# A change to a kernel

A Trainium2 kernel in raw Bass. Each change is traced through the code before it is run; then its result is given, and at the end why.

## The inputs

From the reference program:

~~~python
D_MODEL = 1024
BATCH = 1
SEQ = 512
DEPTH = 2
CHUNK = 64
HEAD_DIM = 64
GROUP_WIDTH = D_MODEL // 4
N_HEADS = GROUP_WIDTH // HEAD_DIM
ROPE_THETA = 10000.0
NEG_INF = -1e30
A_PREV_CHUNKS = 8
REL_CLIP = 128
MLA_NOPE_DIM = HEAD_DIM
MLA_ROPE_DIM = HEAD_DIM // 2
MLA_V_DIM = HEAD_DIM
MLA_Q_RANK = 192
MLA_KV_RANK = 128
Q_BLOCK = 128
SWA_WINDOW = 128
SWA_PREV_CHUNKS = SWA_WINDOW // CHUNK
SWA_KV_HEADS = 2
MEM_LEN = 256
MEM_HEADS = 4
SPLIT_WIDTHS = (
    GROUP_WIDTH, GROUP_WIDTH, GROUP_WIDTH, GROUP_WIDTH,
    MLA_Q_RANK, MLA_KV_RANK, MLA_ROPE_DIM, GROUP_WIDTH,
    GROUP_WIDTH, SWA_KV_HEADS * HEAD_DIM, SWA_KV_HEADS * HEAD_DIM, GROUP_WIDTH,
    GROUP_WIDTH, GROUP_WIDTH,
)
PROJ_WIDTH = sum(SPLIT_WIDTHS)
MIX_WIDTH = D_MODEL
FOURIER_WIDTH = MIX_WIDTH // 2
N_HEADS_2 = (MIX_WIDTH - FOURIER_WIDTH) // HEAD_DIM
N_KV_HEADS = 2
KV_GROUP = N_HEADS_2 // N_KV_HEADS
WINDOW = 128
BLOCK = 128
D_FF = 2816
CONV_WIDTH = 3
EPS = 1e-6
def setup_inputs(seed=0):
    out = dict(first_inputs(seed))
    for name, value in second_inputs(seed + 1).items():
        if name != "x":
            out[name + "_2"] = value
    return out
def setup_inputs(seed=0):
    import zlib
    import numpy as np
    out = dict(_drawn_inputs(seed))
    spreads = {}
    factors = {'rel_bias': 5.623,
     'mla_q_norm': 8.0,
     'w_uq': 2.736,
     'mla_kv_norm': 8.0,
     'swa_sinks': 8.0,
     'norm1_2': 3.302,
     'b_fourier_2': 3.193,
     'q_norm_2': 7.105,
     'k_norm_2': 7.786,
     'sink_2': 8.0,
     'g_fourier_out_2': 6.106,
     'g_attn_out_2': 5.27,
     'norm2_2': 5.481,
     'conv_b_2': 5.363}
    for name, (base, spread) in spreads.items():
        noise = np.random.default_rng([zlib.crc32(name.encode()), seed]).standard_normal(out[name].shape)
        drawn = base * np.exp(spread * noise) if base else spread * noise
        out[name] = __import__('jax').numpy.asarray(drawn.astype(out[name].dtype))
    for name, factor in factors.items():
        out[name] = (out[name] * factor).astype(out[name].dtype)
    return out
~~~

## The kernel

This version passes the check below. Parts that the changes do not touch are left out, as marked.

~~~python
from contextlib import ExitStack
import numpy as np
import concourse.bass as bass
from concourse import mybir
ALU = mybir.AluOpType
ACT = mybir.ActivationFunctionType
AX = mybir.AxisListType
F32 = mybir.dt.float32
F32R = mybir.dt.float32r
I32 = mybir.dt.int32
P = 128
DEPTH = 2
TOK = 512
DM = 1024
KD = DM // P
TT = TOK // P
HD = 64
# ... lines 18 to 30 left out
RING = 4
PIECES = 8
SCALE_B = float((HD + HD // 2) ** -0.5)
# ... lines 34 to 92 left out
def ring_plan():
    plan, uses, at, places = {}, [0] * 8, [0], [0]
    def take(*names, banks=range(RING)):
        for name in names:
            b = banks[at[0] % len(banks)]
            take_on(b, name)
            at[0] += 1
# ... lines 100 to 122 left out
    for l in range(DEPTH):
        for s in range(2):
            take(*[("w", l, t) for t in W_IN_TILES[2 * s:2 * s + 2]])
            if l == 0:
                take(*[(("mk", "mv")[s], l, t) for t in range(2)])
        take(*[("w", l, t) for t in W_IN_TILES[4:AHEAD]], ("tv", l, "av0"), ("tv", l, "av1"))
        interleave(pairs_block1(l), b1_units(l), 1)
        take(*[("wout", l, t) for t in range(KD)])
        ahead = l + 1 < DEPTH
        take(*[("mk", l + 1, 0)] * ahead, ("mean", l), ("mean_bc", l), *[("mk", l + 1, 1), ("mv", l + 1, 0)] * ahead, ("var", l), ("ln_bc", l),
             *[("mv", l + 1, 1)] * ahead)
    for l in range(DEPTH):
        take(("q", l, 0), ("q", l, 1))
        take_on(4, ("ms", 2 * l))
# ... lines 137 to 143 stand in the diff
        for h, (f0, nf) in enumerate(HALVES):
            for f in range(f0, f0 + nf):
                take(("gate", l, f))
                if f == 1:
                    take_on(5, ("inv_bc", 2 * l + 1))
                take(("val", l, f))
                if f == 0:
                    take_on(4, ("ms", 2 * l + 1))
            take(*[("down", l, h, t) for t in range(KD)])
# ... lines 153 to 189 left out
def build(nc, dram, out):
# ... lines 191 to 193 left out
    with ctx:
        base = -(-nc.sbuf_base // 64) * 64
        at = [base]
        def place(name, shape, dt, offset=None):
            size = int(np.prod(shape[1:])) * 4
            where = at[0] if offset is None else offset
            if offset is None:
                at[0] += -(-size // 32) * 32
            return nc.alloc_sbuf_tensor_at(name, shape, dt, offset=where)
# ... lines 203 to 206 left out
        xh = place("xh", [P, KD, TOK], F32R)
        xl = place("xl", [P, KD, TOK], F32R)
        g = place("g", [P, KD, TOK], F32)
        probs = place("probs", [P, 3, TOK], F32)
        probs_t = place("probs_t", [P, 2, TOK], F32)
        tmp = place("tmp", [P, 4, TOK], F32)
# ... lines 213 to 219 stand in the diff
        sin64 = place("sin64", [P, TOK], F32)
        cos32 = place("cos32", [P, TOK], F32)
        sin32 = place("sin32", [P, TOK], F32)
        vec = place("vec", [P, n_vec], F32)
        convw = place("convw", [P, DEPTH, FT, 8], F32)
        neg_max = place("neg_max", [P, 2, 8], F32)
# ... lines 226 to 230 left out
        rtok = place("rtok", [P, 8], F32)
        one_row = place("one_row", [P, 2], F32)
        union = at[0]
        km = place("km", [P, 2, MEM], F32, union)
        vm = place("vm", [P, 2, MEM], F32, union + 2048)
        o1 = [union + 4096]
        def place1(name, shape, dt=F32):
            t = place(name, shape, dt, o1[0])
            o1[0] += int(np.prod(shape[1:])) * 4
            return t
        qa, ka, va = place1("qa", [P, 2, TOK]), place1("ka", [P, 2, TOK]), place1("va", [P, TT, 256])
        qb, kb, vb = place1("qb", [P, 4, TOK]), place1("kb", [P, 4, TOK]), place1("vb", [P, TT, 256])
        qc, kc, vc = place1("qc", [P, 2, TOK]), place1("kc", [P, TOK]), place1("vc", [P, TT, P])
        qm = place1("qm", [P, 2, TOK])
        raw = place1("raw", [P, 3, TOK])
        at_b = union + 4096 + (2 * 2 * TOK + TT * 256 + 4 * TOK) * 4
# ... lines 247 to 249 left out
        lat_h = place("lat_h", [P, 3, TOK], F32R, union + 4096)
        lat_l = place("lat_l", [P, 3, TOK], F32R, union + 4096 + 3 * TOK * 4)
        o1[0] = union
        mix_h = place("mix_h", [P, KD, TOK], F32R, union)
        mix_l = place("mix_l", [P, KD, TOK], F32R, union + 16384)
        u_h, u_l = place1("u_h", [P, TT, TOK], F32R), place1("u_l", [P, TT, TOK], F32R)
        a_h, a_l = place1("a_h", [P, 4, SEQF], F32R), place1("a_l", [P, 4, SEQF], F32R)
        pq_h = place("pq_h", [P, 5, SEQF], F32R, union)
        pq_l = place("pq_l", [P, 5, SEQF], F32R, union + 5 * SEQF * 4 + 24)
        y_sq = place("y_sq", [P, 4, TOK], F32, union + 4 * TT * TOK * 2)
        act_h = place("act_h", [P, 12, TOK], F32R, union)
        act_l = place("act_l", [P, 12, TOK], F32R, union + 12 * TOK * 4)
        q2, k2, v2 = place1("q2", [P, 4, TOK]), place1("k2", [P, TOK]), place1("v2", [P, TT, P])
        eo = place1("eo", [P, 2, 3, P])
# ... lines 264 to 269 stand in the diff
            return (probs[:, 0, :], probs[:, 1, :], probs[:, 2, :], w_fold[:, 0:TOK], w_fold[:, TOK:2 * TOK])[t]
        def V(name, k=0, n=1, rows=slice(0, P)):
            c0 = vec_cols[name][0] + k
            return vec[rows, c0:c0 + n]
        banks = [ctx.enter_context(nc.psum_tensor(f"ring{i}", [P, 512], F32)) for i in range(RING)]
        s_bank = [ctx.enter_context(nc.psum_tensor(f"scores{i}", [P, 512], F32)) for i in range(2)]
        o_bank = [ctx.enter_context(nc.psum_tensor(f"outs{i}", [P, 512], F32)) for i in range(2)]
        banks += s_bank + o_bank
        sems = {}
        def S(name):
            if name not in sems:
                sems[name] = ctx.enter_context(nc.semaphore(name))
            return sems[name]
        class Chain:
            def __init__(self, eng, name):
                self.eng, self.sem, self.n, self.i, self.per = eng, S(name), 0, None, 0
            def step(self, ins):
                self.n += 1
                ins.then_inc(self.sem, 1)
                self.eng.wait_ge(self.sem, self.n if self.i is None else self.i * self.per + self.n)
# ... lines 290 to 295 left out
        def bank(name):
            return banks[ring[name][1]]
        def wait_full(eng, name, i=None, per=0):
            v = ring[name][0] + 1
            eng.wait_ge(S("ring_full"), v if i is None else i * per + v)
        def freed(name):
            return S(f"ring_freed{ring[name][1]}")
        def wait_taken(eng, name, i=None, per=0):
            v = ring[name][2] + 1
            eng.wait_ge(freed(name), v if i is None else i * per + v)
# ... lines 306 to 351 left out
        def _(sp):
            def load(slot, chunk, row, use, width, kind, reuse, by_act, pieces):
                if reuse:
                    sp.wait_ge(S("w_split"), chunk(-1))
                sp.dma_start(w_stage[:, slot, 0:width], dram[kind][row]).then_inc(S(f"w_landed{slot}"), 16)
                if not reuse and slot == 0:
                    sp.dma_start(mem_f[:, :, :], dram["mem"]).then_inc(S("mem_loaded"), 16)
                elif not reuse:
                    load_constants()
# ... lines 361 to 367 stand in the diff
                sp.dma_start(bias_r[:, :, :], bass.AP(dram["relb"].tensor, 1, [[1, P], [BIAS_ROW, 4], [1, TOK]])).then_inc(S("bias_loaded"), 16)
            stream_loop(sp, load)
        @block.gpsimd
        def _(pool):
            pool.wait_ge(S("one_row_set"), 1)
            def split(slot, chunk, row, use, width, kind, reuse, by_act, pieces):
                if not by_act:
# ... lines 375 to 377 left out
                    for n in range(pieces):
                        cols = slice(n * width // pieces, (n + 1) * width // pieces)
                        ins = nc.gpsimd.tensor_tensor(w_hi[:, slot, cols], w_stage[:, slot, cols],
                                                      one_row[:, 0:1].to_broadcast([P, width // pieces]), ALU.mult)
                    ins.then_inc(S("w_hi_done"), 1)
# ... lines 383 to 385 left out
                if by_act == "fold":
                    source, width = w_fold, 2 * FOLD_COLS
                    pool.wait_ge(S(f"w_landed{slot}"), use(0) * 16 + 16)
                    for n in range(pieces):
# ... lines 390 to 392 left out
                        ins = nc.gpsimd.tensor_tensor(w_fold[:, mirrored if 2 * n >= pieces else cols], w_stage[:, slot, cols],
                                                      w_stage[:, slot, mirrored], ALU.subtract if 2 * n >= pieces else ALU.add)
                    ins.then_inc(S("w_folded"), 1)
# ... lines 396 to 398 left out
                for n in range(pieces):
                    cols = slice(n * width // pieces, (n + 1) * width // pieces)
                    ins = nc.gpsimd.tensor_tensor(w_lo[:, slot, cols], source[:, cols], w_hi[:, slot, cols].bitcast(F32), ALU.subtract)
                ins.then_inc(S("w_split"), 1)
            stream_loop(pool, split)
        @block.tensor
        def _(pe):
# ... lines 406 to 409 left out
            def mm(o, lhs, rhs, start, stop, last=False):
                ins = nc.tensor.matmul(o, lhs, rhs, start=start, stop=stop, skip_group_check=True)
                if last:
                    ins.then_inc(S("ring_full"), 1)
                elif used[0]:
                    ins.then_inc(S("w_used"), 1)
                    used[0] = False
                return ins
# ... lines 418 to 421 left out
            def acquire(name, i=None, per=0):
                v = ring[name][2]
                if v > 0:
                    pe.wait_ge(freed(name), v if i is None else i * per + v)
                return bank(name)
            def wtile(arr, slot, k, t):
                return arr[:, slot, k * 256 + t * P:k * 256 + t * P + P]
            def proj(name, slot, t, i=None, per=0, ready=None, halves=False):
                o = acquire(name, i, per)
# ... lines 431 to 439 left out
            def attention(pairs, l, block, between):
                N = len(pairs)
                for t in range(N + 2):
                    if t < N:
# ... lines 444 to 446 left out
                        for it in pairs[t]:
                            nc.tensor.matmul(acquire(("S", it["n"]))[:, 0:it["nb"] * P], q_of(it), k_of(it, l),
                                             start=True, stop=True, skip_group_check=True).then_inc(S("scores_ready"), 1)
                    if t >= 2:
# ... lines 451 to 458 left out
                        for j in range(it["nb"]):
                            for it in pair:
                                lo = 64 * it["par"]
                                ins = nc.tensor.matmul(o_bank[it["o"] % 2][lo:lo + 64, it["qt"] * P:it["qt"] * P + P], v_of(it, l, j),
                                                       probs_t[:, it["par"], j * P:j * P + P], start=(j == 0), stop=(j == it["nb"] - 1),
                                                       skip_group_check=True)
                                if j == it["nb"] - 1:
                                    ins.then_inc(S("pv_done"), 1)
                    if 1 <= t <= N:
                        for it in pairs[t - 1]:
                            pe.wait_ge(S("exp_done"), it["n"] + 1)
                            o = acquire(("T", it["n"]))
                            for j in range(it["nb"]):
                                ins = nc.tensor.transpose(o[:, j * P:j * P + P], probs[:, it["n"] % 3, j * P:j * P + P], ident[:, :])
                            ins.then_inc(S("ring_full"), 1)
# ... lines 474 to 477 left out
            def spread_heads(o):
                pe.wait_ge(S("inv_ready"), o + 1)
                b = acquire(("bc", o))
                for qt in range(TT):
                    for par in range(2):
                        c = 4 * par + qt
                        ins = nc.tensor.matmul(b[64 * par:64 * par + 64, qt * P:qt * P + P], row_inv[:, o % 2, c:c + 1].to_broadcast([P, HD]),
                                               ident[:, :], start=True, stop=True, skip_group_check=True)
                ins.then_inc(S("ring_full"), 1)
            def operands_ready(it, l):
                if it["branch"] == "W":
                    wait_taken(pe, ("k_bc", l))
                    wait_taken(pe, ("tv2", l))
# ... lines 491 to 503 left out
            def mean(name, col, tiles, ready, first=True, last=True):
                o = acquire(name) if first else bank(name)
                for k, x in enumerate(tiles):
                    ready(k)
                    rows = x.shape[0]
                    for t in range(TT):
                        ins = nc.tensor.matmul(o[:, col + t:col + t + 1], x[:, t * P:t * P + P], ones[0:rows, 0:1],
                                               start=(first and k == 0 and t == 0), stop=(k == len(tiles) - 1), skip_group_check=True)
                if last:
                    ins.then_inc(S("ring_full"), 1)
            def spread(name, r, col):
                o = acquire(name)
                for t in range(TT):
                    ins = nc.tensor.transpose(o[:, t * P:t * P + P], r[:, col + t:col + t + 1].to_broadcast([P, P]), ident[:, :])
                ins.then_inc(S("ring_full"), 1)
            def after(name, first):
                return lambda k: pe.wait_ge(S(name), first + k + 1)
            def transpose_all(name, source, x):
                wait_taken(pe, source)
                o = acquire(name)
                for j in range(TT):
                    ins = nc.tensor.transpose(o[:, j * P:j * P + P], x[:, j * P:j * P + P], ident[:, :])
                ins.then_inc(S("ring_full"), 1)
            def later_projections(l, c0):
                def tile(name, parts, c, w):
                    o = acquire(("w", l, name))
# ... lines 530 to 550 left out
                spread(("lat_q", l), rtok, 0)
                spread(("lat_kv", l), rtok, 4)
# ... lines 553 to 560 left out
                for h in range(4):
                    o = acquire(("uk", l, h))
# ... lines 563 to 568 left out
                for t in range(TT):
                    o = acquire(("uv", l, t))
# ... lines 571 to 575 left out
                for h in range(4):
                    o = acquire(("uq", l, h))
# ... lines 578 to 585 left out
            def u_tile(l, c, t, ch, halves=False):
                o = acquire(("u", l, t, ch))
# ... lines 588 to 593 left out
            def fourier(l, c0):
# ... lines 595 to 603 left out
                def sequence_transform(cs, i, last=True):
                    pe.wait_ge(S("u_split"), 2 * TT * l + TT * (i + 1))
                    o = acquire(("A", l, cs, i))
# ... lines 607 to 624 left out
                for i in range(2):
                    o = acquire(("pq", l, i))
# ... lines 627 to 632 left out
                for i in range(3):
                    m = P if i < 2 else 1
                    o = acquire(("pq", l, 2 + i))
# ... lines 636 to 645 left out
                for ot in range(4):
                    o = acquire(("yP", l, ot))
# ... lines 648 to 653 left out
                    o = acquire(("yQ", l, ot))
# ... lines 655 to 658 left out
            def memory(l, half, t):
# ... lines 660 to 663 left out
                o = acquire((("mk", "mv")[half], l, t))
# ... lines 665 to 672 left out
            for l in range(DEPTH):
# ... lines 674 to 678 left out
                        proj(("w", l, W_IN_TILES[2 * s + t]), c % 2, t, ready=KD * l if s + t == 0 else None, halves=c + t == 0)
                    if l == 0:
                        for t in range(2):
                            memory(l, s, t)
                c0 = b1_chunk(l, 2) - 2
                with pe.Fori(0, AHEAD // 4 - 1) as i:
                    for s in range(2, 4):
# ... lines 686 to 692 stand in the diff
                c = c0 + 13
                with pe.Fori(0, 2) as i:
                    for s in range(2):
                        begin_chunk(i * 2 + (c + s))
                        for t in range(2):
                            o = acquire(("wout", l, 2 * s + t), i, 1)
# ... lines 699 to 714 left out
                spread(("ln_bc", l), rtok, 0)
                if ahead:
                    memory(l + 1, 1, 1)
            for l in range(DEPTH):
                c0 = b2_chunk(l, 0)
                for t in range(4):
# ... lines 721 to 726 left out
                    if t == 2:
                        pe.wait_ge(S("norm_inv"), 2 * l + 1)
                        spread(("inv_bc", 2 * l), rtok, 0)
                c = c0 + 2
                begin_chunk(c)
                proj(("k", l), c % 2, 0)
                proj(("v", l), c % 2, 1)
                wait_taken(pe, ("v", l))
                o = acquire(("tv2", l))
                for j in range(TT):
                    ins = nc.tensor.transpose(o[:, j * P:j * P + P], tmp[:, 3, j * P:j * P + P], ident[:, :])
# ... lines 738 to 752 stand in the diff
                o = acquire(("k_bc", l))
                for j in range(TT):
                    for h in range(2):
                        ins = nc.tensor.matmul(o[h * HD:h * HD + HD, j * P:j * P + P], head_inv[:, 4, j, h:h + 1].to_broadcast([P, HD]),
                                               ident[:, :], start=True, stop=True, skip_group_check=True)
                ins.then_inc(S("ring_full"), 1)
# ... lines 759 to 762 left out
                spread(("yf_bc", l), rtok, 0)
                spread(("ya_bc", l), rtok, 4)
                c = c0 + 8
                with pe.Fori(0, 2) as i:
                    for s in range(2):
                        begin_chunk(i * 2 + (c + s))
                        for t in range(2):
                            name = ("wo", l, 2 * s + t)
                            o = acquire(name, i, 1)
# ... lines 772 to 777 left out
                for h, (f0, nf) in enumerate(HALVES):
                    first = 0
                    if h == 0:
# ... lines 781 to 788 left out
                        spread(("inv_bc", 2 * l + 1), rtok, 0)
# ... lines 790 to 798 left out
                    with pe.Fori(0, 2) as i:
                        for s in range(4):
                            begin_chunk(i * 4 + (c + s))
                            o = acquire(("down", l, h, s), i, 1)
# ... lines 803 to 810 left out
        def _(act):
            A = nc.scalar.activation
            chain = Chain(act, "act_chain")
            def load(dst, src, name):
                act.dma_start(dst, src).then_inc(S(name), 16)
            for k in range(0, KD, 2):
                load(xt[:, k:k + 2, :], dram["x"][:, k:k + 2, :], f"x_loaded{k // 2}")
            def swap_halves(dst, src, rows, half, name):
                for first in range(rows.start, rows.stop, 2 * half):
                    for a, b in ((first, first + half), (first + half, first)):
                        act.dma_start(dst[a:a + half], src[b:b + half]).then_inc(S(name), 16)
            def load_bias(l):
                load(bias_r[:, :, :], bass.AP(dram["relb"].tensor, l * 4 * BIAS_ROW + 1, [[1, P], [BIAS_ROW, 4], [1, TOK]]), "bias_loaded")
            def round_chunk(c, width=SLOT, half=None, folded=None):
# ... lines 825 to 833 left out
                ins = A(w_hi[:, c % 2, first:last], source[:, first:last], ACT.Copy)
                if half != 0:
                    ins.then_inc(S("w_hi_done"), 1)
# ... lines 837 to 859 left out
            def attention(pairs, l, block, take_sums, after_out, between):
                N = len(pairs)
                for t in range(N + 4):
# ... lines 863 to 867 left out
                    if t < N:
                        for it in pairs[t]:
# ... lines 870 to 873 left out
                            A(probs[:, n % 3, 0:w], bank(("S", n))[:, 0:w], ACT.Exp, bias=per_row(neg_max, it),
# ... lines 875 to 888 left out
            def evac(name, dst, func=ACT.Copy, rows=slice(0, P), cols=slice(0, TOK), **kw):
                wait_full(act, name)
                A(dst, bank(name)[rows, cols], func, **kw).then_inc(freed(name), 1)
            for l in range(DEPTH):
                def w(t):
                    return ("w", l, t)
                for t in range(2):
                    evac(w(f"aq{t}"), qa[:, t, :], scale=0.125)
# ... lines 897 to 901 left out
                for t in range(2):
                    evac(w(f"ak{t}"), ka[:, t, :])
                round_chunk(b1_chunk(l, 1) + 2)
                if l == 0:
                    for t in range(2):
                        take_memory(l, 1, t)
                    round_chunk(mem_chunk(0, 1) + 2)
                for t in range(2):
                    evac(w(f"av{t}"), qb[:, t, :])
# ... lines 911 to 917 stand in the diff
                round_chunk(b1_chunk(l, 3) + 2)
                for t in range(2):
                    evac(w(f"mq{t}"), qm[:, t, :], scale=0.125)
                round_chunk(b1_chunk(l, 4) + 2)
                for t in range(2):
                    evac(w(f"mg{t}"), g[:, 6 + t, :], ACT.Silu)
                def token_major(name, dst):
                    wait_full(act, name)
                    A(dst, bank(name)[:, :].rearrange("p (j c) -> p j c", j=TT), ACT.Copy).then_inc(freed(name), 1)
                for t in range(2):
                    token_major(("tv", l, f"av{t}"), va[:, :, t * P:t * P + P])
                def later_projections():
# ... lines 930 to 938 left out
                    for n, k, name, rows, sq_rows in ((3, 2, "bkv", P, P), (7, 0, "bq0", P, P), (11, 1, "bq1", 96, 64)):
# ... lines 940 to 943 left out
                        chain.step(A(raw[0:rows, k, :], bank(w(name))[0:rows, :], ACT.Copy))
                        A(tmp[0:sq_rows, k, :], bank(w(name))[0:sq_rows, :], ACT.Square).then_inc(freed(w(name)), 1)
                    yield from until(15)
                    evac(w("ck"), kc[:, :])
# ... lines 948 to 950 left out
                    chain.step(A(stat[:, 0:4], bank(("lat_ms", l))[:, 0:4], ACT.Sqrt, bias=V("eps6"), scale=1024.0 / 192))
                    evac(("lat_ms", l), stat[:, 4:8], ACT.Sqrt, cols=slice(4, 8), bias=V("eps6"), scale=1024.0 / 128)
# ... lines 953 to 958 left out
                    evac(w("cq0"), qc[:, 0, :], scale=0.125)
# ... lines 960 to 968 left out
                    evac(w("cq1"), qc[:, 1, :], scale=0.125)
# ... lines 970 to 976 left out
                    evac(w("cv"), qb[:, 2, :])
                    for n in range(2):
                        yield from until(30 + n)
                        round_chunk(b1_chunk(l, 11), half=n)
                        for h in (2 * n, 2 * n + 1):
                            evac(("uk", l, h), kb[0:64, h, :], rows=slice(0, 64))
                    yield from until(32)
                    token_major(("tv", l, "cv"), vc[:, :, :])
                    for n in range(2):
                        yield from until(33 + n)
                        for t in (2 * n, 2 * n + 1):
                            evac(("uv", l, t), vb[:, t, :], cols=slice(0, 256))
                    for n in range(2):
                        yield from until(35 + n)
                        for h in (2 * n, 2 * n + 1):
                            evac(("uq", l, h), qb[0:96, h, :], rows=slice(0, 96), scale=SCALE_B)
# ... lines 993 to 999 left out
                    evac(w("cg0"), g[:, 4, :])
                    yield from until(44)
                    evac(w("cg1"), g[:, 5, :], ACT.Silu)
# ... lines 1003 to 1005 left out
                    for t in range(2):
                        yield from until(52 + 8 * t)
                        evac(w(f"bg{t}"), g[:, 2 + t, :], ACT.Silu)
# ... lines 1009 to 1013 left out
                if ahead:
                    load(mem_f[:, :, :], dram["mem"], "mem_loaded")
# ... lines 1016 to 1019 left out
                    split_memory(l + 1)
                round_chunk(b1_chunk(l, 16))
                if ahead:
                    for half in range(2):
                        round_chunk(mem_chunk(l + 1, half))
                    take_memory(l + 1, 0, 0)
                else:
# ... lines 1027 to 1032 stand in the diff
                if ahead:
                    take_memory(l + 1, 0, 1)
                    round_chunk(b1_chunk(l + 1, 0))
                    take_memory(l + 1, 1, 0)
                evac(("var", l), stat[:, 4:8], ACT.Sqrt, cols=slice(0, 4), bias=V("eps5"))
                for k in range(KD):
                    act.wait_ge(S("ln_scaled"), KD * l + k + 1)
                    chain.step(A(xt[:, k, :], xt[:, k, :], ACT.Identity, bias=V(("lnb", l), k)))
# ... lines 1041 to 1050 left out
            for l in range(DEPTH):
# ... lines 1052 to 1055 left out
                for t in range(5):
                    name = ("q", l, t) if t < 4 else ("k", l)
                    wait_full(act, name)
                    A(head_sq(t), bank(name)[:, :], ACT.Square).then_inc(S("head_sq"), 1)
                    if t in (1, 3):
                        round_chunk(b2_chunk(l, 2 + t // 2))
                        for n in (t - 1, t):
                            wait_taken(act, ("q", l, n))
                        swap_halves(g[:, t - 1:t + 1, :], q2[:, t - 1:t + 1, :], slice(0, P), 32, f"q_swapped{t // 2}")
                wait_taken(act, ("k", l))
                swap_halves(g[:, 4, :], k2[:, :], slice(0, P), 32, "k_swapped")
# ... lines 1067 to 1072 stand in the diff
                def u_side(n):
                    name = ("u", l, n % TT, n // TT)
                    wait_full(act, name)
                    A(eo[:, n % 2, 0, :], bank(name)[:, P:2 * P], ACT.Copy, scale=rtok[:, n % TT:n % TT + 1]).then_inc(S("u_side"), 1)
                def parts(tile, n):
                    return tile[:, n % TT, :].rearrange("p (s c) -> p s c", s=2)[:, :, n // TT * P:n // TT * P + P]
                def u_hi(n):
# ... lines 1080 to 1131 left out
                def take_sums(it):
                    evac(("bc", it["o"]), g[:, 4 + it["tile"], :])
# ... lines 1134 to 1199 left out
        def _(dve):
            v = nc.vector
            chain = Chain(dve, "dve_chain")
            step = chain.step
# ... lines 1204 to 1230 left out
            for l in range(DEPTH):
                step(v.tensor_scalar(neg_sink[:, l, 0:4], V(("sinkc", l), 0, 4), -1.0, None, ALU.mult))
                step(v.tensor_scalar(neg_sink[:, l, 4:12], V(("sink2", l), 0, 8), -1.0, None, ALU.mult))
            step(v.tensor_copy(tmp[:, 0, :], pos_i[:, :]))
            for n, inv in enumerate(("invf64", "invf32")):
                ang, turns, r = g[:, 2 * n, :], tmp[:, 2, :], g[:, 2 * n, :]
                step(v.tensor_scalar(ang, tmp[:, 0, :], V(inv), None, ALU.mult))
                step(v.tensor_scalar(turns, ang, float(1 / TWO_PI), magic, ALU.mult, ALU.add))
                step(v.tensor_scalar(turns, turns, magic, None, ALU.subtract))
                for c in (c1, c2, c3):
                    step(v.scalar_tensor_tensor(out=r, in0=turns, scalar=-c, in1=r, op0=ALU.mult, op1=ALU.add))
                rc = g[:, 2 * n + 1, :]
                step(v.tensor_scalar(rc, r, float(np.pi / 2), None, ALU.add))
                step(v.tensor_scalar(turns, rc, float(np.pi), -TWO_PI, ALU.is_gt, ALU.mult))
# ... lines 1245 to 1251 stand in the diff
            def rope(swapped, x, rows, cosine, sine, outs, sem):
                v.tensor_tensor(swapped, swapped, sine[rows, :], ALU.mult).then_inc(S("sine_part"), 1)
                sines_done[0] += 1
                step(v.tensor_tensor(x, x, cosine[rows, :], ALU.mult))
                dve.wait_ge(S("sine_part"), sines_done[0])
                for dst in outs:
                    v.tensor_tensor(dst, x, swapped, ALU.add).then_inc(S(sem), 1)
# ... lines 1259 to 1286 left out
            def mask_and_max(it, l):
# ... lines 1288 to 1302 left out
                return v.tensor_tensor_reduce(out=blocks, in0=blocks, in1=masks[:, 5 + m0:5 + m0 + nb, :],
                                              scale=head_inv[:, it["pair"], it["qt"], it["par"]:it["par"] + 1],
                                              scalar=neg_sink[:, l, 4 + h:5 + h], op0=ALU.add, op1=ALU.min, accum_out=top)
            sinks = [0]
            def row_sums(pair):
# ... lines 1308 to 1310 left out
                if it["sink"]:
                    sinks[0] += 2
                    dve.wait_ge(S("sink_exp"), sinks[0])
                    step(v.tensor_tensor(sums, sums, sink_exp[:, :], ALU.add))
# ... lines 1315 to 1325 left out
            def x_lo(k, gain=None):
                dve.wait_ge(S("x_hi"), KD * x_stage[0] + k + 1)
                if gain is None:
                    ins = v.tensor_tensor(xl[:, k, :], xt[:, k, :], xh[:, k, :].bitcast(F32), ALU.subtract)
                else:
                    ins = v.scalar_tensor_tensor(out=xl[:, k, :], in0=xt[:, k, :], scalar=V(gain, k), in1=xh[:, k, :].bitcast(F32),
                                                 op0=ALU.mult, op1=ALU.subtract)
                ins.then_inc(S("x_split"), 1)
                if k == KD - 1:
                    x_stage[0] += 1
            for l in range(DEPTH):
                dve.wait_ge(S("bias_loaded"), 16 * (l + 1))
                for h in range(4):
                    step(v.tensor_tensor(bias_r[:, h, P - 1::-1], bias_r[:, h, P - 1::-1], masks[:, 1, :], ALU.add))
                full = slice(0, P)
                rr = slice(64, 96)
                def later_projections():
# ... lines 1343 to 1349 left out
                    v.reciprocal(rtok[:, :], stat[:, :]).then_inc(S("lat_inv"), 1)
# ... lines 1351 to 1353 left out
                    v.scalar_tensor_tensor(out=raw[:, 0, :], in0=raw[:, 0, :], scalar=V(("gq", l)), in1=bank(name)[:, :],
                                           op0=ALU.mult, op1=ALU.mult).then_inc(S("lat_normed"), 1)
                    v.scalar_tensor_tensor(out=raw[0:64, 1, :], in0=raw[0:64, 1, :], scalar=V(("gq", l), 1, 1, slice(0, 64)),
                                           in1=bank(name)[0:64, :], op0=ALU.mult, op1=ALU.mult).then_inc(S("lat_normed"), 1)
# ... lines 1358 to 1361 left out
                    v.scalar_tensor_tensor(out=raw[:, 2, :], in0=raw[:, 2, :], scalar=V(("gkv", l)), in1=bank(name)[:, :],
                                           op0=ALU.mult, op1=ALU.mult).then_inc(S("lat_normed"), 1)
# ... lines 1364 to 1367 left out
                    rope(tmp[:, 3, :], kc[:, :], full, cos64, sin64, [kc[:, :]], "rope_done")
# ... lines 1369 to 1377 left out
                    rope(tmp[:, 0, :], qc[:, 0, :], full, cos64, sin64, [qc[:, 0, :]], "rope_done")
                    yield from until(32)
                    dve.wait_ge(S("cq1_swapped"), 64 * (l + 1))
                    rope(tmp[:, 1, :], qc[:, 1, :], full, cos64, sin64, [qc[:, 1, :]], "rope_done")
# ... lines 1382 to 1389 left out
                def scale_gate(it):
# ... lines 1391 to 1400 left out
                    v.tensor_tensor(g[:, tile, :], bank(name)[:, :], g[:, tile, :], ALU.mult).then_inc(freed(name), 1)
                def gate_pair(it, part):
                    n, tile = it["o"] % 8, it["tile"]
                    if part == 0:
                        wait_taken(dve, ("bc", it["o"]))
                        dve.wait_ge(S("pv_done"), it["n"] + 1)
                        v.tensor_tensor(g[:, tile, :], o_bank[it["o"] % 2][:, :], g[:, tile, :], ALU.mult).then_inc(S("out_taken"), 1)
# ... lines 1408 to 1415 left out
                for k in range(KD):
                    wait_full(dve, ("wout", l, k))
                    v.scalar_tensor_tensor(out=xt[:, k, :], in0=xt[:, k, :], scalar=ALPHA, in1=bank(("wout", l, k))[:, :], op0=ALU.mult,
# ... lines 1419 to 1426 left out
                step(v.tensor_copy(stat[:, 0:4], bank(("mean", l))[:, 0:4]))
# ... lines 1428 to 1439 left out
                v.reciprocal(rtok[:, 0:4], stat[:, 4:8]).then_inc(S("ln_inv"), 1)
                wait_full(dve, ("ln_bc", l))
                for k in range(KD):
                    v.scalar_tensor_tensor(out=xt[:, k, :], in0=xt[:, k, :], scalar=V(("lng", l), k), in1=bank(("ln_bc", l))[:, :],
                                           op0=ALU.mult, op1=ALU.mult).then_inc(S("ln_scaled"), 1)
# ... lines 1445 to 1453 left out
            for l in range(DEPTH):
                def norm_inv(n):
                    wait_taken(dve, ("ms", n))
                    v.reciprocal(rtok[:, 0:4], stat[:, 0:4]).then_inc(S("norm_inv"), 1)
# ... lines 1458 to 1466 left out
                def branch_norm(k):
                    bc = ("yf_bc" if k < 4 else "ya_bc", l)
                    wait_full(dve, bc)
                    v.scalar_tensor_tensor(out=g[:, k, :], in0=g[:, k, :], scalar=V(("gf" if k < 4 else "ga", l), k % 4), in1=bank(bc)[:, :],
                                           op0=ALU.mult, op1=ALU.mult).then_inc(S("mix_normed"), 1)
                def mix_lo(k):
# ... lines 1473 to 1479 stand in the diff
                    v.scalar_tensor_tensor(out=q2[:, t, :] if t < 4 else k2[:, :], in0=bank(name)[:, :], scalar=V(("qn" if t < 4 else "kn", l)),
                                           in1=tmp[:, 0, :], op0=ALU.mult, op1=ALU.mult).then_inc(freed(name), 1)
                def rotated(t):
                    dve.wait_ge(S(f"q_swapped{t // 2}" if t < 4 else "k_swapped"), 64 * (l + 1))
                    x = q2[:, t, :] if t < 4 else k2[:, :]
                    rope(g[:, t, :], x, full, cos64, sin64, [x], "rope2_done")
# ... lines 1486 to 1488 left out
                rotated(1)
                scaled(3)
                scaled(4)
                rotated(2)
                rotated(3)
                name = ("v", l)
# ... lines 1495 to 1505 stand in the diff
                dve.wait_ge(S("head_std"), l + 1)
                step(v.reciprocal(head_inv[:, :, :, :], head_inv[:, :, :, :]))
                v.tensor_scalar(head_inv[:, 0:4, :, :], head_inv[:, 0:4, :, :], -1.0, None, ALU.mult).then_inc(S("head_inv"), 1)
                dve.wait_ge(S("rope2_done"), 5 * l + 5)
                name = ("k_bc", l)
                wait_full(dve, name)
                v.tensor_tensor(k2[:, :], k2[:, :], bank(name)[:, :], ALU.mult).then_inc(freed(name), 1)
                def u_fold(n):
                    name, t = ("u", l, n % TT, n // TT), n % TT
                    dve.wait_ge(S("u_side"), 2 * TT * l + n + 1)
                    for part, op in ((1, ALU.add), (2, ALU.subtract)):
                        ins = v.scalar_tensor_tensor(out=eo[:, n % 2, part, :], in0=bank(name)[:, 0:P], scalar=rtok[:, t:t + 1],
                                                     in1=eo[:, n % 2, 0, :], op0=ALU.mult, op1=op)
                    ins.then_inc(freed(name), 1)
# ... lines 1520 to 1562 left out
                def take_pair(it, part):
                    k = it["tile"]
                    if part == 0:
                        wait_taken(dve, ("bc", it["o"]))
                        dve.wait_ge(S("pv_done"), it["n"] + 1)
                        v.tensor_tensor(g[:, 4 + k, :], o_bank[it["o"] % 2][:, :], g[:, 4 + k, :], ALU.mult).then_inc(S("out_taken"), 1)
# ... lines 1569 to 1572 left out
                v.reciprocal(rtok[:, :], stat[:, :]).then_inc(S("mix_inv"), 1)
# ... lines 1574 to 1594 left out
                for h, (f0, nf) in enumerate(HALVES):
                    def glu(i, first):
                        for s in range(2):
                            f = FT * l + f0 + first + s
                            for kind, c in (("gate", 0), ("val", 1)):
                                name = (kind, l, f0 + first + s)
                                wait_full(dve, name, i, 4)
                                v.tensor_tensor(bank(name)[:, :], bank(name)[:, :], tmp[:, 0, :], ALU.mult).then_inc(S("normed"), 1)
                            for kind, c in (("gate", 0), ("val", 1)):
# ... lines 1604 to 1606 left out
                                step(v.scalar_tensor_tensor(out=cc[:, 1:TOK], in0=hh[:, 0:TOK - 1], scalar=convw[:, l, i * 2 + (f0 + first + s), 4 * c:4 * c + 1],
                                                            in1=cc[:, 1:TOK], op0=ALU.mult, op1=ALU.add))
                                v.scalar_tensor_tensor(out=cc[:, 0:TOK - 1], in0=hh[:, 1:TOK], scalar=convw[:, l, i * 2 + (f0 + first + s), 4 * c + 2:4 * c + 3],
                                                       in1=cc[:, 0:TOK - 1], op0=ALU.mult, op1=ALU.add).then_inc(freed(name), 1)
                            wait_taken(dve, ("val", l, f0 + first + s), i, 1)
                            dve.wait_ge(S("silu_done"), i * 2 + (f + 1))
                            v.tensor_tensor(o_bank[s][:, :], o_bank[s][:, :], g[:, 4 * s + 3, :], ALU.mult).then_inc(S("prod_done"), 1)
# ... lines 1614 to 1636 left out
def padded(a):
    a = a.reshape(P, -1)
    return np.concatenate([a, np.zeros((P, SLOT - a.shape[1]), np.float32)], 1)
def head_cols(heads, first=0):
    return np.concatenate([np.arange(first + h * HD, first + h * HD + HD) for h in heads])
def half_sign(n):
    return np.where(np.arange(P)[:, None] // n % 2 == 0, -1.0, 1.0).astype(np.float32)
def layouts(i):
# ... lines 1645 to 1650 left out
    for l in range(DEPTH):
# ... lines 1652 to 1660 left out
        cols["bq1"] = np.concatenate([w[:, 1152:1216], w[:, 1344:1376], zero((DM, 32), np.float32)], 1)
        cols["bkv"], cols["ck"], cols["cv"] = w[:, 1216:1344], w[:, 1888:2016], w[:, 2016:2144]
        ukv = x["w_ukv"][l].reshape(P, 4, 2, HD).transpose(0, 2, 1, 3).reshape(P, 512)
# ... lines 1664 to 1666 left out
        for k in range(CHUNK_BG + 1):
            if k == CHUNK_CV:
                mixed.append(padded(tiles_of(cols["cv"])))
            elif k == CHUNK_U:
                mixed.append(padded(np.concatenate([uq[:P], np.concatenate([uq[P:], zero((64, 384), np.float32)], 0), ukv], 1)))
# ... lines 1672 to 1683 left out
    seq = np.concatenate([cosm[:, :SEQF], sinm[:, :SEQF]], 1).astype(np.float32)
    mirror = (TOK - np.arange(FOLDED)) % TOK
    mirror[0] = FOLDED
    def halved(t, axis):
        a, b = np.take(t, [0], axis), np.take(t, [FOLDED], axis)
        middle = np.take(t, np.arange(1, FOLDED), axis)
        return np.concatenate([(a + b) / 2, middle, (a - b) / 2], axis)
    cos_t = halved(halved(cosm[:FOLDED + 1, :FOLDED + 1] / TOK, 0), 1)
    by_rows = lambda t: tiles_of(np.pad(t, ((0, 0), (0, t.shape[1] % 2)))).reshape(P, -1)
    edge = np.zeros((P, SEQF))
    edge[0, :FOLDED + 1] = cos_t[FOLDED]
    channel = np.concatenate([by_rows(cos_t[:FOLDED]), by_rows(sinm[:FOLDED, :FOLDED] / TOK), edge], 1).astype(np.float32)
# ... lines 1696 to 1713 left out
    for n, (f0, nf) in enumerate(HALVES):
        f[f"down{n}"] = np.ascontiguousarray(down[:, f0:f0 + nf].transpose(0, 3, 2, 1, 4)).reshape(DEPTH * KD, P, nf * P)
    f["x"] = tiles_of(x["x"][0].T)
    f["mem"] = tiles_of(x["mem"][0].T)
    f["pos"] = x["positions"]
    rb = x["rel_bias"]
# ... lines 1720 to 1726 stand in the diff
    none = np.zeros((P, P))
    f["masks"] = np.stack([prev, diag, none, none, none, np.where(ki < qi, NEG, 0.0), none, np.where(ki > qi, NEG, 0.0)], 1).astype(np.float32)
    inv64 = (10000.0 ** (-np.arange(0, 64, 2) / 64)).astype(np.float32)
    inv32 = (10000.0 ** (-np.arange(0, 32, 2) / 32)).astype(np.float32)
    inv64b = (np.float32(1.0) / (10000.0 ** (np.arange(0, 64, 2) / 64)).astype(np.float32)).astype(np.float32)
    ang = (np.arange(TOK, dtype=np.float32)[None, :] * inv64b[:, None]).astype(np.float32)
    f["cos_w"] = np.tile(np.cos(ang.astype(np.float64)).astype(np.float32), (4, 1))
    f["sin_w"] = np.tile(np.sin(ang.astype(np.float64)).astype(np.float32), (4, 1)) * half_sign(32)
    cols, n = vector_columns()
    vec = zero((P, n), np.float32)
# ... lines 1737 to 1744 left out
    for l in range(DEPTH):
        put(("gq", l), by_tile(np.concatenate([x["mla_q_norm"][l], zero(64, np.float32)])))
# ... lines 1747 to 1762 left out
def kernel(**inputs):
# ... lines 1764 to 1767 left out
    dram = {k: nc.dram_tensor(f"in_{k}", a.shape, mybir.dt.from_np(a.dtype), kind="ExternalInput").ap() for k, a in arrays.items()}
    out = nc.dram_tensor("out_t", (KD, P, TOK), F32, kind="ExternalOutput").ap()
    build(nc, dram, out)
# ... lines 1771 to 1773 left out
~~~

## The check

Each version is built for the chip and then run in the instruction-level simulator with its race detector on. The run must end, and the outputs must be finite and agree with the reference within bounds. A version can fail by a data race, a semaphore race, a deadlock, NaN or inf, wrong values, a read of memory that it has not written, or a refusal by the build. The simulator fills memory that was never written with NaN and refuses most reads of bytes that still belong to an earlier tile.

## Change 1, to the kernel above

~~~diff
--- before.py
+++ after.py
@@ -137,7 +137,7 @@
         take(("q", l, 2))
         take_on(5, ("inv_bc", 2 * l))
         take(("q", l, 3), ("k", l), ("v", l))
-        take(("tv2", l), ("hms", l), ("u", l, 0, 0), ("u", l, 1, 0), ("k_bc", l))
+        take(("tv2", l), ("hms", l), ("u", l, 0, 0), ("hmt", l), ("u", l, 1, 0), ("k_bc", l))
         interleave(pairs_block2(l), fourier_units(l), 2)
         take(("mix_ms", l), ("yf_bc", l), ("ya_bc", l))
         take(*[("wo", l, t) for t in range(KD)])
@@ -213,7 +213,6 @@
         pos_i = place("pos_i", [P, TOK], I32, at[0] - 4 * TOK * 4)
         ident = place("ident", [P, P], F32)
         ones = place("ones", [P, 1], F32)
-        head_ones = place("head_ones", [P, 2], F32)
         masks = place("masks", [P, 8, P], F32)
         bias_r = place("bias_r", [P, 4, TOK], F32)
         cos64 = place("cos64", [P, TOK], F32)
@@ -264,6 +263,7 @@
         w_fold = place1("w_fold", [P, 2 * FOLD_COLS])
         head_inv = place1("head_inv", [P, 5, TT, 2])
         yp = place1("yp", [P, 2, SEQF])
+        head_ones = place("head_ones", [P, 40], F32, union + 25 * TOK * 4)
         y_squares = [y_sq[:, k, :] for k in range(4)]
         ya_squares = [tmp[:, 1, :], tmp[:, 2, :], tmp[:, 3, :], probs[:, 0, :]]
         def head_sq(t):
@@ -361,7 +361,7 @@
             def load_constants():
                 sp.dma_start(vec[:, :], dram["vec"]).then_inc(S("vec_loaded"), 16)
                 sp.dma_start(pos_i[:, :], bass.AP(dram["pos"].tensor, 0, [[0, P], [1, TOK]])).then_inc(S("pos_loaded"), 16)
-                for dst, key in ((ident, "ident"), (ones, "ones"), (head_ones, "head_ones")):
+                for dst, key in ((ident, "ident"), (ones, "ones")):
                     sp.dma_start(dst[:, :], dram[key]).then_inc(S("const_loaded"), 16)
                 sp.dma_start(masks[:, :, :], dram["masks"]).then_inc(S("const_loaded"), 16)
                 sp.dma_start(convw[:, :, :, :], dram["convw"]).then_inc(S("const_loaded"), 16)
@@ -686,7 +686,7 @@
                         begin_chunk(i * 2 + (c0 + s))
                         for t in range(2):
                             proj(("w", l, W_IN_TILES[2 * s + t]), (c0 + s) % 2, t, i, 1)
-                pe.wait_ge(S("const_loaded"), 16 * 5)
+                pe.wait_ge(S("const_loaded"), 16 * 4)
                 for t in range(2):
                     transpose_all(("tv", l, f"av{t}"), ("w", l, f"av{t}"), qb[:, t, :])
                 attention(PAIRS[l], l, 1, later_projections(l, c0))
@@ -738,15 +738,22 @@
                 ins.then_inc(S("ring_full"), 1)
                 o = acquire(("hms", l))
                 pe.wait_ge(S("head_sq"), 5 * (l + 1))
-                for t in range(5):
-                    x = head_sq(t)
+                pe.wait_ge(S("tables_loaded"), 48)
+                for t in (0, 1, 2, 3, 4):
+                    g0 = 32 * (t % 4)
+                    ins = nc.tensor.matmul(o[g0:g0 + 32, :], head_ones[:, 2:34] if t < 4 else head_ones[:, 0:32], head_sq(t),
+                                           start=(t < 4), stop=(t > 0), skip_group_check=True)
+                ins.then_inc(S("ring_full"), 1)
+                def head_columns():
+                    wait_taken(pe, ("hms", l))
+                    o = acquire(("hmt", l))
                     for j in range(TT):
-                        ins = nc.tensor.matmul(o[:, 8 * t + 2 * j:8 * t + 2 * j + 2], x[:, j * P:j * P + P], head_ones[:, :],
-                                               start=(t == 0 and j == 0), stop=True, skip_group_check=True)
-                ins.then_inc(S("ring_full"), 1)
+                        ins = nc.tensor.transpose(o[:, j * P:j * P + P], probs[:, 0, j * P:j * P + P], ident[:, :])
+                    ins.then_inc(S("ring_full"), 1)
                 begin_chunk(c0 + 3)
                 for _ in u_tile(l, c0 + 3, 0, 0):
                     pass
+                head_columns()
                 for _ in u_tile(l, c0 + 3, 1, 0):
                     pass
                 pe.wait_ge(S("head_inv"), l + 1)
@@ -911,7 +918,7 @@
                 round_chunk(b1_chunk(l, 2) + 2)
                 if l == 0:
                     act.wait_ge(S("vec_loaded"), 16)
-                    act.wait_ge(S("const_loaded"), 16 * 5)
+                    act.wait_ge(S("const_loaded"), 16 * 4)
                     rotary_tables()
                 for t in range(2):
                     evac(w(f"ag{t}"), g[:, t, :], ACT.Silu)
@@ -1027,6 +1034,7 @@
                     act.wait_ge(S("rope_done"), 11 * DEPTH)
                     load(cos64[:, :], dram["cos_w"], "tables_loaded")
                     load(sin64[:, :], dram["sin_w"], "tables_loaded")
+                    load(head_ones[:, :], dram["head_ones"], "tables_loaded")
                 for k in range(KD):
                     act.wait_ge(S("centred"), KD * l + k + 1)
                     A(g[:, k, :], xt[:, k, :], ACT.Square).then_inc(S("centred_sq"), 1)
@@ -1067,6 +1075,7 @@
                 name = ("tv2", l)
                 wait_full(act, name)
                 A(v2[:, :, :], bank(name)[:, :].rearrange("p (j c) -> p j c", j=TT), ACT.Copy).then_inc(freed(name), 1)
+                evac(("hms", l), probs[:, 0, :])
                 act.wait_ge(S("head_ms"), l + 1)
                 chain.step(A(head_inv[:, 0:4, :, :], head_inv[:, 0:4, :, :], ACT.Sqrt, bias=V("eps6x64"), scale=64.0))
                 A(head_inv[:, 4, :, :], head_inv[:, 4, :, :], ACT.Sqrt, bias=V("eps6")).then_inc(S("head_std"), 1)
@@ -1245,7 +1254,7 @@
                 step(v.tensor_tensor(rc, rc, turns, ALU.add))
                 v.tensor_scalar(rc, rc, lim, -lim, ALU.min, ALU.max).then_inc(S("angles"), 1)
                 v.tensor_scalar(r, r, lim, -lim, ALU.min, ALU.max).then_inc(S("angles"), 1)
-            dve.wait_ge(S("const_loaded"), 16 * 5)
+            dve.wait_ge(S("const_loaded"), 16 * 4)
             dve.wait_ge(S("sines"), 4)
             dve.wait_ge(S("one_row_set"), 1)
             sines_done = [0]
@@ -1473,7 +1482,7 @@
                     dve.wait_ge(S("mix_hi"), KD * (DEPTH + l) + k + 1)
                     v.tensor_tensor(mix_l[:, k, :], g[:, k, :], mix_h[:, k, :].bitcast(F32), ALU.subtract).then_inc(S("mix_split"), 1)
                 norm_inv(2 * l)
-                dve.wait_ge(S("tables_loaded"), 32)
+                dve.wait_ge(S("tables_loaded"), 48)
                 def scaled(t):
                     name = ("q", l, t) if t < 4 else ("k", l)
                     dve.wait_ge(S("head_sq"), 5 * l + t + 1)
@@ -1495,11 +1504,13 @@
                 wait_full(dve, name)
                 v.tensor_tensor(tmp[:, 3, :], bank(name)[:, :], tmp[:, 0, :], ALU.mult).then_inc(freed(name), 1)
                 rotated(4)
-                name = ("hms", l)
+                name = ("hmt", l)
+                step(v.tensor_tensor(rtok[:, 4:8], rtok[:, 0:4], rtok[:, 0:4], ALU.mult))
                 wait_full(dve, name)
-                step(v.tensor_tensor(rtok[:, 4:8], rtok[:, 0:4], rtok[:, 0:4], ALU.mult))
-                inv2 = rtok[:, 4:8].unsqueeze(1).unsqueeze(3).to_broadcast([P, 5, TT, 2])
-                v.tensor_tensor(head_inv[:, :, :, :], bank(name)[:, 0:40].rearrange("p (t j h) -> p t j h", t=5, j=TT), inv2,
+                cells = bank(name)[:, :].rearrange("p (j t c) -> p t j c", j=TT, t=4)
+                step(v.tensor_tensor(head_inv[:, 0:4, :, :], cells[:, :, :, 0:2],
+                                     rtok[:, 4:8].unsqueeze(1).unsqueeze(3).to_broadcast([P, 4, TT, 2]), ALU.mult))
+                v.tensor_tensor(head_inv[:, 4, :, :], cells[:, 0, :, 2:4], rtok[:, 4:8].unsqueeze(2).to_broadcast([P, TT, 2]),
                                 ALU.mult).then_inc(freed(name), 1)
                 wait_taken(dve, name)
                 dve.sem_inc(S("head_ms"), 1)
@@ -1720,7 +1731,7 @@
     f["relb"] = np.ascontiguousarray(np.pad(rb, ((0, 0), (0, 0), (0, BIAS_ROW - rb.shape[2])), mode="edge"))
     f["ident"] = np.eye(P, dtype=np.float32)
     f["ones"] = np.full((P, 1), 1.0 / DM, np.float32)
-    f["head_ones"] = np.kron(np.eye(2), np.full((HD, 1), 1.0 / HD)).astype(np.float32)
+    f["head_ones"] = np.pad(np.kron(np.eye(2), np.full((HD, 1), 1.0 / HD)), ((0, 0), (2, 36))).astype(np.float32)
     qi, ki = np.arange(P)[:, None], np.arange(P)[None, :]
     prev = np.where((qi >= 64) & (ki < 64), NEG, 0.0)
     diag = np.where((qi < 64) & (ki >= 64), NEG, 0.0)
~~~

### Trace

**Step 1, the hunks in order.**
- `ring_plan`: `("hmt", l)` is inserted between `("u", l, 0, 0)` and `("u", l, 1, 0)`.
- Placement: `head_ones` leaves the permanent area and becomes `[P, 40]` at `union + 25 * TOK * 4`.
- SP: `const_loaded` gets one DMA fewer. The PE, ACT and DVE waits go from 16*5 to 16*4.
- PE: `hms` becomes five matmuls of 32 output rows by 512 columns. `head_columns` adds four transposes into `hmt`.
- ACT: a third `tables_loaded` DMA, and `evac(("hms", l), probs[:, 0, :])`.
- DVE: `tables_loaded` wait 48, and `head_inv` is built from `hmt`.
- Host: `head_ones` is padded.

**Step 2, ring order.** The plan gives tv2, hms, u(0,0), hmt, u(1,0), k_bc. PE runs tv2, the five matmuls, `u_tile(.., 0, 0)`, `head_columns()`, `u_tile(.., 1, 0)`, k_bc. The orders agree, so the `ring_full` numbers fit. The `wo` loop takes four names per trip (trip 0: names 0-3, last trip: 4-7), so a name lands on the same bank in both trips at any starting offset. A shift of one does not disturb `i*per + v`.

**Step 3, bytes of `head_ones`.** It covers union+51200 to union+51360. In block 1: km and vm 4096; qa, ka, va to 16384; qb, kb, vb to 36864; qc, kc, vc to 45056; qm to 49152; raw to 55296. So it lies on `raw[:, 1, 0:40]`. In block 2, act_h and act_l end at 49152. With SEQF 258 (`FOLDED + 1` made even) a_l ends at 24640, q2 32832, k2 34880, v2 36928, eo 40000. If FOLD_COLS is 1024, w_fold ends at 48192, head_inv at 48352, yp at 50416. The value of FOLD_COLS is not printed, but w_fold could grow by nearly 200 columns before yp reached 51200. The printed block 2 layout leaves the tile alone through both layers.

**Step 4, does the DMA overwrite `raw` while it is in use?** The load sits in the non-ahead branch, the last layer, after `act.wait_ge(S("rope_done"), 11 * DEPTH)`. The ropes done by DVE are covered by that wait. The latent splits of raw feed the `uq` matmuls, and ACT has already waited for those in `evac(("uq", l, h), ...)`. Both of these kinds of raw reader are ordered before the DMA. Since block 1 finishes both layers before block 2, raw is not written again.

**Step 5, load counts.** `const_loaded` now counts ident, ones, masks and convw: 4*16 = 64, and all three printed waits ask for 64. `tables_loaded` counts 3*16 = 48. PE and DVE ask for 48, the full total, so no partial completion can satisfy them. The Trainium skill's DMA page says that only the full count means the data landed; these waits meet that. The DRAM array is 2+2+36 = 40 columns, the same as the tile.

**Step 6, the matmuls.** Columns 2 and 3 of `head_ones` hold 1/64 on their own halves; the others are zero. t=0 with `[:, 2:34]` puts its sums in output rows 0 and 1, zeros in 2 to 31. t=1, 2, 3 do the same at rows 32, 64, 96. t=4 has g0 = 32*(4%4) = 0 and `[:, 0:32]`, so its sums go to rows 2 and 3 and zeros are added to rows 0 and 1. The four groups write all 128 rows and 512 columns, exactly 2 KiB per partition. No unwritten PSUM is read.

**Step 7, do the starts of t=1 to 3 clear the bits that t=4 needs?** Flags: t=0 start, no stop; 1 to 3 start and stop; t=4 stop only. The skill's PSUM page says that a start clears the bank only over the 32-partition quadrants it writes. Those three write quadrants 1, 2 and 3; quadrant 0 keeps the bits from t=0, so t=4 adds. Rows 2, 3 become 0 + key sum.

**Step 8, is the operand at partition 96 legal?** The output `o[96:128, :]` is 32 rows at 32j, K is 128 and N is 512. The skill's tensor engine page lists start partitions 0/32/64/96 for the column tile. This is the first printed matmul there; no printed line refuses it.

**Step 9, evacuation and transposes.** ACT waits for `ring_full` of hms, then overwrites `probs[:, 0, :]`, which is `head_sq(0)`; the five matmuls have finished. PE does `wait_taken(pe, ("hms", l))` before reading it. The next ACT writes to probs come after `head_ms`, which DVE gives only after hmt is full. Read and rewrite are thus ordered.

**Step 10, a cycle?** ACT waits head_ms, DVE waits hmt, PE must first finish u(0,0). That needs chunk c0+3, which ACT rounds at t == 3 in `round_chunk(b2_chunk(l, 2 + t // 2))`, before the wait. u(0,0) takes the bank of k, freed in `scaled(4)`; hmt takes that of v, freed before DVE's hmt wait. u(1,0) follows tv2, freed by the v2 copy; k_bc follows hms, freed by the evac. None of these waits points back. After k_bc a later reuse of the bank of u(0,0) needs u(0,0) freed. `u_side(0)` needs only the full bank, but where DVE calls `u_fold` is left out.

**Step 11, DVE views.** hmt column is j*128 + 32*t + c. The rearrange yields p t j c, so `cells[:, :, :, 0:2]` is (4, 4, 2), matching `head_inv[:, 0:4]`. The key view `cells[:, 0, :, 2:4]` is (4, 2), matching `head_inv[:, 4]`. The two broadcasts of `rtok[:, 4:8]` follow j in both. Each instruction has one PSUM input. The first is stepped, the second increments `freed` once, and `wait_taken` precedes `sem_inc(head_ms)`. The rtok step moved before `wait_full` reads nothing from the bank; earlier PE readers of columns 4 to 7 are spreads whose banks DVE has consumed.

**Step 12, weighing.** No printed line gives a fault. The riskiest new access is the accumulation of t=4 in quadrant 0 after three other starts in the bank, closed by `g0 = 32 * (t % 4)` keeping those starts in other quadrants. The transposed read of `probs[:, 0, :]` is closed by `wait_taken(pe, ("hms", l))`. Remaining doubt lies with partition 96 in the builder and the unseen `u_fold` order. The forecast is that the version passes.

Verdict before the run: it passes the check (chance of passing: 77 in 100).

### Result

The version passed the check.

## Why change 1 passed

A near version read memory that it had not written, or went out of bounds:

~~~text
RuntimeError: Attempt to read data for sbuf tensor head_ones_113 (id: 70) accessed memory that's potentially conflicting with
  - act_l_106 (line 202, 
~~~

From that version to this one:

~~~diff
--- before.py
+++ after.py
@@ -263,6 +263,6 @@
         w_fold = place1("w_fold", [P, 2 * FOLD_COLS])
         head_inv = place1("head_inv", [P, 5, TT, 2])
-        head_ones = place1("head_ones", [P, 40])
         yp = place1("yp", [P, 2, SEQF])
+        head_ones = place("head_ones", [P, 40], F32, union + 25 * TOK * 4)
         y_squares = [y_sq[:, k, :] for k in range(4)]
         ya_squares = [tmp[:, 1, :], tmp[:, 2, :], tmp[:, 3, :], probs[:, 0, :]]
~~~

The weakest place is where `head_ones` lives. Its permanent slot is removed, and it is loaded once, by `load(head_ones[:, :], dram["head_ones"], "tables_loaded")` at the end of block 1. PE reads it in block 2 of both layers. Between those reads, layer 0's feed-forward part uses `act_l`, placed at `union + 12 * TOK * 4` with 12 tiles: union+24576 to union+49152.

The line that keeps it right is `head_ones = place("head_ones", [P, 40], F32, union + 25 * TOK * 4)`. It covers union+51200 to union+51360, beyond `act_l` and, if FOLD_COLS is 1024 and SEQF 258, beyond `yp`, which ends at union+50416.

In the near version `place1` put it straight after `head_inv`, at union+48352 to union+48512 under the same values. That is inside `act_l`, the tensor the message names. Likely the refused read is layer 1's `head_ones[:, 2:34]` matmul, after `act_l` of layer 0 had taken the bytes.

The new bytes still overlap `raw[:, 1, :]` (union+51200 to union+53248). The load comes late in block 1's last layer, after the wait for `rope_done` at 11 * DEPTH. The deciding rule, from the code and the message: bytes loaded once must stay untouched until their last read.

The trace in hindsight. The forecast was right. Step 3 decided it: it set `head_ones` at union+51200 against `act_h` and `act_l` ending at 49152, through both layers. Step 12 ranked the quadrant accumulation as riskiest, though the near version broke on placement. Step 3 guessed FOLD_COLS and SEQF; the near message agrees with that layout but does not prove it. Steps 4 and 10 lean on left-out lines for some `raw` readers and for the `u_fold` order. The pass settles, for the build and simulator, the output at partition 96, that order and the accumulation across the four quadrants; the chip is not run.

To carry over. When a constant loaded once moves from permanent space into a reused region, compute its byte range and compare it with every tensor placed there by explicit offset between the load and the last layer's read, not only with its neighbours in the allocation sequence.
